# A change to a kernel

A Trainium2 kernel in raw Bass. Each change is traced through the code before it is run; then its result is given, and at the end why.

## The inputs

From the reference program:

~~~python
D_MODEL = 1024
BATCH = 1
SEQ = 256
DEPTH = 1
DEC_BATCH = 8
DEC_SEQ = 8
PAST_LEN = 2048
PAGE_SIZE = 128
GLA_HEADS = 4
GLA_DK = D_MODEL // 8
GLA_DV = D_MODEL // 4
GLA_KEY = GLA_HEADS * GLA_DK
GLA_VAL = GLA_HEADS * GLA_DV
GATE_RANK = 16
GATE_NORMALIZER = 16.0
GLA_CHUNK = 64
RMS_EPS = 1e-6
POOL_GROUPS = 4
POOL_WIDTH = D_MODEL // 2
POOL_GC = POOL_WIDTH // POOL_GROUPS
POOL_WINDOWS = (2, 4, 8, 16)
POOL_WMAX = 16
POOL_BUF = POOL_WMAX - 1
N_EXPERTS = 32
TOP_K = 4
D_FF = D_MODEL
SWIGLU_LIMIT = 7.0
GLU_ALPHA = 1.702
MOE_BLOCK = 128
LN_EPS = 1e-5
DEEPNORM_ALPHA = (2.0 * DEPTH) ** 0.25
DEEPNORM_BETA = (8.0 * DEPTH) ** -0.25
IN_SIZES = (GLA_KEY, GLA_KEY, GLA_VAL, GATE_RANK, GLA_VAL, POOL_WIDTH, D_MODEL, D_MODEL)
N_IN = sum(IN_SIZES)
kernel_name = 'gla_pool_gated_moe_deepnorm_step'
~~~

The reference program's inputs, by name, type and shape:

~~~text
x_prompt: float32 [1, 256, 1024]
x_sample: float32 [8, 8, 1024]
state_gla: float32 [1, 8, 4, 128, 256]
state_pool: float32 [1, 8, 15, 512]
w_in: float32 [1, 1024, 5648]
w_gk2: float32 [1, 16, 512]
b_gk: float32 [1, 512]
gla_norm_w: float32 [1, 256]
w_branch_gla: float32 [1, 1024, 1024]
w_pool_grp: float32 [1, 4, 128, 128]
pool_scale: float32 [1, 512]
w_branch_pool: float32 [1, 512, 1024]
b_gates: float32 [1, 2048]
w_out: float32 [1, 1024, 1024]
ln1_g: float32 [1, 1024]
ln1_b: float32 [1, 1024]
w_router: float32 [1, 1024, 32]
b_router: float32 [1, 32]
w_gu: float32 [1, 32, 1024, 2048]
b_gu: float32 [1, 32, 2048]
w_down: float32 [1, 32, 1024, 1024]
b_down: float32 [1, 32, 1024]
ln2_g: float32 [1, 1024]
ln2_b: float32 [1, 1024]
~~~

## The kernel

This version passes the check below. Parts that the changes do not touch are left out, as marked.

~~~python
from contextlib import ExitStack
import concourse.bass as bass
from concourse import mybir
D = 1024
KC = D // 128
NP, B, L = 256, 8, 8
NS = B * L
NT = NP + NS
HEADS, DK, DV = 4, 128, 256
C = 64
PBUF = 15
NE, TOPK = 32, 4
CAP = 64
# ... lines 14 to 27 left out
WIDE = 2 * UNIT
# ... lines 29 to 37 left out
UP_UNITS, DOWN_UNITS = KC // 2, KC // 4
# ... lines 39 to 132 left out
RES = 3840
# ... lines 134 to 137 left out
SLOT_T = 8376
WS = 8696
# ... lines 140 to 143 left out
MX = 14336
RT = 14344
ACTT = 14848
LISTS = ACTT
U1 = 15360
BDR = 15872
GWT = 16896
# ... lines 151 to 153 left out
SAMPLE_T = MX + 184
def build(nc, x_p, x_s, state_gla, state_pool, w_gk2, w_grp,
# ... lines 156 to 163 left out
    with ExitStack() as ctx:
        def sem(name):
            return ctx.enter_context(nc.semaphore(name))
        f32r = mybir.dt.float32r
        with nc.sbuf_tensor("under_x", [128, G], f32), nc.sbuf_tensor("x_alone", [128, KC * NT], f32) as x_alone:
            pass
        with nc.sbuf_tensor("arena_r", [128, ARENA], f32r) as ar_r, \
                nc.sbuf_tensor("ring_r", [128, MORE_AT, UNIT], f32r) as ring_r:
            pass
        ar = ctx.enter_context(nc.sbuf_tensor("arena", [128, ARENA], f32))
        ring = ctx.enter_context(nc.sbuf_tensor("ring", [128, MORE_AT, UNIT], f32))
        with nc.sbuf_tensor("alone_r", [128, WIDE], f32r) as alone_r:
            pass
        alone = ctx.enter_context(nc.sbuf_tensor("alone", [128, WIDE], f32))
# ... lines 178 to 180 left out
        ps = [ctx.enter_context(nc.psum_tensor(f"bank{i}", [128, 512], f32)) for i in range(8)]
        def reg(at, n, *dims, p=128, p0=0):
            v = ar[p0:p0 + p, at:at + n]
            if len(dims) == 1:
                v = v.rearrange("p (a b) -> p a b", a=dims[0])
            if len(dims) == 2:
                v = v.rearrange("p (a b c) -> p a b c", a=dims[0], b=dims[1])
            return v
# ... lines 189 to 207 left out
        xr = reg(VR, 3 * D, 3)
# ... lines 209 to 227 left out
        up_pad = reg(BB, 4 * (PBUF + NP), 4)
# ... lines 229 to 238 left out
        pool_out_s = ar[0:NS, SS:SS + 512]
        ln1 = (reg(KR, D), reg(BB, D))
        ln2 = (alone[:, 0:D], alone[:, D:2 * D])
        ln2_both = (alone[:, 2 * D:2 * D + 512], alone[:, 2 * D + 512:3 * D])
# ... lines 243 to 247 left out
        bdn_rows = ar[0:3 * NE, BDR:BDR + D]
        bdn_parts = ar_r[0:3 * NE, RES:RES + D]
        gw3 = reg(SLOT_T, 9 * NE, 3, 3)
        gwt = ar_r[0:3 * NE, GWT:GWT + NT]
# ... lines 252 to 255 left out
        y = reg(Y, 3 * D, 3)
        hrow = y
        h_parts = ([ar_r[:, HIGH_H + t * D:HIGH_H + (t + 1) * D] for t in range(3)],
                   [ar_r[:, at:at + D] for at in (LOW0, LOW1, LOW2)])
# ... lines 260 to 263 left out
        actt = reg(ACTT, 512, KC)
# ... lines 265 to 269 left out
        res_parts = (ar_r[:, RES:RES + D], ar_r[:, BDR:BDR + D])
        slot_t = (ar_r[:, SLOT_T:SLOT_T + NT], ar_r[:, GWT:GWT + NT])
        slot_w = reg(WS, 2)
# ... lines 273 to 281 left out
        st6 = reg(MISC, 12, 2)
        mv = reg(MISC + 12, 2)
        rstd = reg(MISC + 14, 1)
        eps_rms = reg(MISC + 16, 1)
        eps_ln = reg(MISC + 17, 1)
        idxf = reg(MISC + 22, 8)
        sm = reg(MISC + 30, 3 * TOPK, 3)
# ... lines 289 to 294 stand in the diff
        top24 = ar[0:1, LISTS + 4 * NID:LISTS + 4 * NID + RANKS]
        low = ar[0:1, LISTS + 4 * NID + RANKS:LISTS + 4 * NID + 2 * RANKS]
        filled = {i: sem(f"slot{i}_filled") for i in [*range(RING), *range(RING, MORE_AT + MORE, 2)]}
        bank_full = [sem(f"bank{i}_full") for i in range(8)]
        bank_free = [sem(f"bank{i}_free") for i in range(8)]
        x_in = [sem(f"x_in{i}") for i in range(2)]
        alone_in = sem("alone_in")
# ... lines 302 to 372 left out
        ln2_packed = sem("ln2_packed")
        last_down = sem("last_down")
        out_high = sem("out_high")
        out_ready = sem("out_ready")
        last_pieces = sem("last_pieces")
# ... lines 378 to 399 left out
        res_high = sem("res_high")
# ... lines 401 to 405 left out
        slot_ready = sem("slot_ready")
        up_used = sem("up_used")
        down_used = sem("down_used")
# ... lines 409 to 500 left out
        ex = [ps[(i + EX0) % 8] for i in range(8)]
        held = [(ex[5], ex[6]), (ex[7], ex[0])]
        both = ex[1]
# ... lines 504 to 507 left out
        def _(sp):
# ... lines 509 to 542 left out
            def wait_used(n, m=None):
# ... lines 544 to 547 left out
                sp.wait_ge(up_used if was_up else down_used, count)
# ... lines 549 to 561 left out
            for n, after in FIRST_UNITS:
                if after is not None:
                    sp.wait_ge(*full(after))
# ... lines 565 to 589 left out
            with sp.If(count > 0):
                with sp.Fori(0, count) as b:
                    e = sp.value_load(later[0:1, 1, ds(b, 1)], min_val=0, max_val=NE - 1)
                    sp.wait_ge(down_used, b * DOWN_UNITS + NE * DOWN_UNITS)
                    for j in range(EXP_UNITS):
                        load_unit(j < UP_UNITS, e, j if j < UP_UNITS else j - UP_UNITS, LATER_AT + j)
            for t, half, done, count in ((0, 0, y_final_0, 1), (1, 0, y_final, 1), (1, 1, y_final, 2), (0, 1, y_final_0, 2)):
                f0 = half * 512
                sp.wait_ge(done, count)
                sp.dma_start(y_p[0, t * 128:(t + 1) * 128, f0:f0 + 512], y[:, t, f0:f0 + 512]).then_inc(y_stored, 16)
            sp.wait_ge(y_final, 3)
            sp.dma_start(y_s.rearrange("b s d -> (b s) d")[:, 0:512], y[0:NS, 2, 0:512]).then_inc(y_stored, 16)
# ... lines 602 to 605 left out
        def _(pool):
# ... lines 607 to 640 left out
            pool.dma_start(ln1[0], ln1_g[0:1, :].broadcast_to([128, D])).then_inc(ln1_in, 16)
            pool.dma_start(ln1[1], ln1_b[0:1, :].broadcast_to([128, D])).then_inc(ln1_in, 16)
            pool.wait_ge(*full(("lg", 1)))
            pool.dma_start(lists, c_lists).then_inc(late_in, 16)
            for i in range(3):
                pool.dma_start(bdn_rows[i * NE:(i + 1) * NE, :], b_down[0, :, :]).then_inc(bdn_in, 16)
            pool.dma_start(y[NS:NS + 1, 2, :], ln2_g[0:1, :]).then_inc(ln2_in, 16)
            pool.dma_start(y[NS + 32:NS + 33, 2, :], ln2_b[0:1, :]).then_inc(ln2_in, 16)
            pool.wait_ge(ln2_kept, 4)
            for i in range(4):
# ... lines 651 to 656 stand in the diff
            pool.wait_ge(y_gained, 1)
            nc.gpsimd.tensor_tensor(first, first, ln2[1][:, 0:512], ALU.add).then_inc(y_final_0, 1)
            pool.wait_ge(whitened, 2)
            nc.gpsimd.tensor_tensor(second, second, ln2[0][:, 512:], ALU.mult).then_inc(gained, 1)
            pool.wait_ge(stored, 16 * 2)
            pool.wait_ge(ln2_in, 32)
        @block.tensor
        def _(pe):
# ... lines 665 to 673 left out
            def weights_times(kind, i, rhs, chunks=KC, per_unit=2, between=None):
# ... lines 675 to 678 left out
                f0 = (i % per_unit) * 128
                for c in range(chunks):
                    if between is not None:
                        between(c)
                    for a, b in THREE:
                        last = mm(o[:, 0:NT], w[a][:, c, f0:f0 + 128], rhs[b][:, c, :],
# ... lines 685 to 740 left out
            def samples_times(kind, s, acts, counted=None):
                name = (kind + "s", s)
                o = claim(name)
                for c in range(KC):
                    if counted is not None:
                        pe.wait_ge(counted, c + 1)
                    for side in range(2):
                        w = unit(kind, 2 * s + side).rearrange("p (c n) -> p c n", c=KC)
                        last = mm(o[side * NS:(side + 1) * NS, 0:256], acts[c][:, NP:NT], w[:, c, :],
# ... lines 750 to 782 left out
            for h in range(HEADS):
# ... lines 784 to 806 left out
                for vc in range(2):
                    o = outs[vc]
                    f0 = h * DV + vc * 128
# ... lines 810 to 812 left out
                    for c in range(1, NP // C):
                        last = mm(o[:, c * C:(c + 1) * C], sp_st[:, h % 2, c - 1, vc * 128:(vc + 1) * 128],
                                  q[:, h, c * C:(c + 1) * C], start=False, stop=c == NP // C - 1,
                                  skip_group_check=True)
# ... lines 817 to 863 left out
            def turn_h(t, h_count):
                n = TILES[t][1]
                for half in range(2):
                    pe.wait_ge(h_ready, h_count + half)
                    o = claim(("ht", t, half))
                    for c in range(4):
                        f0 = (4 * half + c) * 128
# ... lines 871 to 891 left out
            def turn_block(j):
                pe.wait_ge(freed(("out", j, 1)), NO[("out", j, 1)] // 8 + 1)
                o = claim(("xb", j))
                for c in range(2):
                    f0 = j * 256 + c * 128
# ... lines 897 to 910 left out
            def last_rows(half):
                mm(ex[(6, 5)[half]][:, :], oh1, hrow[:, 1, half * 512:(half + 1) * 512], start=False, stop=True,
                   skip_group_check=True).then_inc(gathered, 1)
# ... lines 914 to 986 left out
            def gather_four(half):
                for c in range(4):
                    f0 = (4 * half + c) * 128
# ... lines 990 to 1002 left out
            def expert_up(where, block, gathers=None, between=(), after=(1, 3)):
                for j in range(UP_UNITS):
                    if gathers is not None and j % 2 == 0:
                        pe.wait_ge(xgt_ready, 2 * gathers - 1 + j // 2)
                    pos, landing = where(j)
                    pe.wait_ge(*landing)
                    w = slot_view(pos).rearrange("p (c n) -> p c n", c=2)
                    for c in range(2):
                        for i in range(2):
                            for side in range(2):
                                last = mm(ex[i][side * CAP:(side + 1) * CAP, :],
                                          xgt[:, 2 * j + c, block * CAP:(block + 1) * CAP],
                                          w[:, c, i * D + side * 512:i * D + (side + 1) * 512],
                                          start=j == 0 and c == 0, stop=j == UP_UNITS - 1 and c == 1)
                    last.then_inc(up_used, 1)
                    if between and j in after:
                        between[after.index(j)]()
            def turn_up(idx):
                pe.wait_ge(hg_ready, idx + 1)
                for c in range(4):
                    nc.tensor.transpose(ex[2][:, c * 128:(c + 1) * 128], hg[:, c * 128:(c + 1) * 128], ident)
                pe.wait_ge(hu_ready, idx + 1)
                for c in range(4):
                    last = nc.tensor.transpose(ex[3][:, c * 128:(c + 1) * 128], hu[:, c * 128:(c + 1) * 128], ident)
                last.then_inc(turned, 1)
            def expert_down(idx, where, between=None):
                pe.wait_ge(act_ready, idx + 1)
                for j in range(DOWN_UNITS):
# ... lines 1031 to 1033 left out
                    for c in range(4):
                        for side in range(2):
                            last = mm(ex[4][side * CAP:(side + 1) * CAP, :], actt[:, 4 * j + c, :],
                                      w[:, c, side * 512:(side + 1) * 512], start=j == 0 and c == 0,
                                      stop=j == DOWN_UNITS - 1 and c == 3)
                    last.then_inc(down_used, 1)
                    if j == 0 and between is not None:
                        between()
            def units(is_up, e, m=None):
                def where(j):
                    n = UNIT_SEQ[(is_up, e, j)]
                    return place(n), landed(n, m)
                return where
            def scatter(pair, of_quad, blocks, part):
                pe.wait_ge(res_ready, blocks)
                pe.wait_ge(slot_ready, pair + 1)
                for i in range(3 * part, 3 * part + 3):
                    t, half = i // 2, i % 2
                    t0 = (0, 128, NT - 128)[t]
                    if i >= 3:
                        pe.wait_ge(added, pair * 6 + i - 2)
                    for a in range(2):
                        last = mm(ex[5 + i % 3][:, :], slot_t[of_quad][:, t0:t0 + 128],
                                  res_parts[a][:, half * 512:(half + 1) * 512], start=a == 0, stop=a == 1)
                    last.then_inc(pieces, 1)
# ... lines 1059 to 1065 left out
            def down_bias(part):
# ... lines 1067 to 1070 left out
                for i in range(3 * part, 3 * part + 3):
                    t0 = (0, 128, NT - 128)[i // 2]
                    f0 = i % 2 * 512
                    if i >= 3:
                        pe.wait_ge(yb_used, i - 2)
                    mm(ex[5 + i % 3][:, :], gwt[:, t0:t0 + 128], bdn_parts[:, f0:f0 + 512],
                       start=True, stop=True).then_inc(yb_full, 1)
            def spread_row(i):
                p0 = NS + 32 * i
# ... lines 1080 to 1084 left out
                for half in range(2):
                    at = CONST + CST["ones"][0]
                    mm(ex[6 + half][:, :], ar[p0:p0 + 1, at:at + 128], y[p0:p0 + 1, 2, half * 512:(half + 1) * 512],
# ... lines 1088 to 1092 left out
            def down_by_columns(j):
# ... lines 1094 to 1100 left out
                for c in range(4):
                    if j == 3 and c == 2:
                        pe.wait_ge(tail_in[2], 16)
                    for side in range(2):
                        last = mm(ex[2 + half][side * CAP:(side + 1) * CAP, 0:256], g1[:, 4 * part + c, :],
                                  w[:, c, side * 256:(side + 1) * 256], start=part == 0 and c == 0, stop=part == 1 and c == 3)
                if part:
# ... lines 1108 to 1123 stand in the diff
                turn_up(e)
                expert_up(units(True, 4 * q + 1, m), 1,
                          between=[turn_weights, lambda: down_bias(0)] if first else [lambda: scatter(2 * quad - 1, 1, e, 0), lambda: scatter(2 * quad - 1, 1, e, 1)])
                if first:
                    expert_down(e, units(False, 4 * q, m), between=lambda: down_bias(1))
                    pe.wait_ge(yb_used, 6)
                    pe.wait_ge(ident_rows, 1)
# ... lines 1131 to 1134 left out
                else:
                    pe.wait_ge(added, 12 * quad - 2)
                    expert_down(e, units(False, 4 * q, m), between=lambda: turn_slots(0))
# ... lines 1138 to 1141 left out
                if first:
                    expert_up(units(True, 2), 2, gathers=2, between=[gather_rest], after=(1,))
                elif m is None:
                    expert_up(units(True, 4 * q + 2), 2, between=[lambda: spread_row(0), lambda: spread_row(1)], after=(0, 2))
                else:
                    expert_up(units(True, 4 * q + 2, m), 2)
                pe.wait_ge(res_ready, e + 1)
                pe.wait_ge(slot_ready, 2 * quad + 1)
                expert_down(e + 1, units(False, 4 * q + 1, m), between=lambda: turn_slots(1))
            def second_pair(q, m=None):
                quad = q if m is None else m + q
                e = 4 * quad + 2
                turn_up(e)
                pe.wait_ge(slot_ready, 2 * quad + 2)
                expert_up(units(True, 4 * q + 3, m), 3,
                          between=[lambda: scatter(2 * quad, 0, e, 0), lambda: scatter(2 * quad, 0, e, 1)])
                def gather_first():
                    pe.wait_ge(onehot_ready, quad + 3)
                    pe.wait_ge(added, 12 * quad + 6)
                    gather_four(0)
                expert_down(e, units(False, 4 * q + 2, m), between=gather_first)
                pe.wait_ge(xgt_ready, 2 * quad + 5)
                gather_four(1)
                turn_up(e + 1)
                expert_up(units(True, 4 * q + 4, m), 0, gathers=quad + 3)
                pe.wait_ge(res_ready, e + 1)
                expert_down(e + 1, units(False, 4 * q + 3, m))
            def final_pair():
                pair, e = NE // 2 - 1, NE - 2
# ... lines 1171 to 1177 stand in the diff
                pe.wait_ge(act_ready, e + 2)
                for j in range(3):
                    down_by_columns(j)
# ... lines 1181 to 1189 stand in the diff
            pe.wait_ge(h_ready, 6)
            last_rows(1)
            released(2)
            turn_rows(0)
            released(3)
            turn_rows(1)
            released(0)
            released(1)
            expert_up(units(True, 0), 0, gathers=1, between=[count_tokens], after=(0,))
# ... lines 1199 to 1209 left out
            with pe.If(count > 0):
                pe.sem_inc(pieces, 6)
                with pe.Fori(0, count) as loop:
# ... lines 1213 to 1217 left out
                    expert_up(lambda j: (LATER_AT + j, landed_later(LATER_AT + j, b)), 0, gathers=b + NE // 4 + 2)
                    turn_up(b + NE)
                    expert_down(b + NE, lambda j: (LATER_AT + UP_UNITS + j, landed_later(LATER_AT + UP_UNITS + j, b)))
                    scatter(b + NE // 2, 0, b + NE + 1, 0)
                    scatter(b + NE // 2, 0, b + NE + 1, 1)
# ... lines 1223 to 1225 left out
        def _(act):
# ... lines 1227 to 1232 left out
            def high_part(n, half):
                act.wait_ge(filled[n % RING], 16 * (n // RING + 1))
                raw, hi, _ = parts(n)
                A(half_of(hi, half), half_of(raw, half), ACT.Copy).then_inc(high_ready, 1)
# ... lines 1237 to 1240 left out
            for i in range(4):
                act.wait_ge(x_in[i // 2], 16)
                A(xt[0][:, 2 * i:2 * i + 2, :], x_raw[:, 2 * i:2 * i + 2, :], ACT.Copy).then_inc(xt_high, 1)
            high_part(0, 1)
            act.wait_ge(small_in, 16 * 3)
            A(wlr_high_part, wlr.unsqueeze(2).broadcast_to([128, KC, 4, 16]), ACT.Copy).then_inc(wlr_made, 1)
# ... lines 1247 to 1249 left out
            A(x_pair[:, :, 0:NS], xt[0][:, :, NP:NT], ACT.Copy).then_inc(x_pair_high, 1)
            for i in range(4):
                act.wait_ge(*full(("k", i)))
                A(k[:, i, :], bank(("k", i))[:, 0:NT], ACT.Copy).then_inc(freed(("k", i)), 1)
                high_after(("k", i))
            act.wait_ge(*full(("lr",)))
            A(lrt, bank(("lr",))[0:32, 0:NT], ACT.Copy).then_inc(lr_ready, 1)
            act.wait_ge(lr_ready, 1)
            act.sem_inc(freed(("lr",)), 1)
            for i in range(4):
                act.wait_ge(*full(("q", i)))
                A(q[:, i, :], bank(("q", i))[:, 0:NT], ACT.Copy, scale=float(DK) ** -0.5)\
# ... lines 1262 to 1265 left out
            link(A(ee[:, :, :], ee[:, :, :], ACT.Exp, scale=-1.0))
# ... lines 1267 to 1269 left out
            def keep_v(j):
                for t, (t0, n) in enumerate(TILES):
                    act.wait_ge(*full(("v", j, t)))
                    A(v[0:n, t, j * 256:(j + 1) * 256], bank(("v", j, t))[128 - n:, 0:256], ACT.Copy)\
# ... lines 1274 to 1277 left out
            A(qe[:, :, :], bb[:, :, :], ACT.Exp, scale=1.0 / 16).then_inc(exp_ready, 1)
            A(ke[:, :, :], bb[:, :, :], ACT.Exp, scale=-1.0 / 16).then_inc(exp_ready, 1)
            A(eb[:, :, :], ee[:, :, :], ACT.Exp, scale=1.0 / 16).then_inc(exp_ready, 1)
            A(bl[:, :, :], bl[:, :, :], ACT.Exp, scale=1.0 / 16).then_inc(exp_ready, 1)
            for j in range(1, 4):
                keep_v(j)
            for t, (t0, n) in enumerate(TILES):
                act.wait_ge(*full(("kt", t)))
                A(klt[:, t, :] if t < 2 else klt_s[0:NS, :], bank(("kt", t))[0:n, :], ACT.Copy).then_inc(klt_ready, 1)
# ... lines 1287 to 1292 left out
            for h in range(HEADS):
# ... lines 1294 to 1304 left out
                for vc in range(2):
                    act.wait_ge(*full(("o", h, vc)))
                    A(sq[:, vc, :], bank(("o", h, vc))[:, 0:NT], ACT.Square).then_inc(sq_ready, 1)
                    A(ot[:, 2 * h + vc, :], bank(("o", h, vc))[:, 0:NT], ACT.Copy).then_inc(freed(("o", h, vc)), 1)
# ... lines 1309 to 1316 left out
                A(rms, bank(("rms", h))[:, 0:NT], ACT.Sqrt, bias=eps_rms, scale=1.0 / DV)\
# ... lines 1318 to 1321 left out
            for half in range(2):
                A(o_parts[0][:, 4 * half:4 * half + 4, :], ot[:, 4 * half:4 * half + 4, :], ACT.Copy).then_inc(o_high, 1)
            act.wait_ge(pads_zero, 1)
            for i in range(4):
                act.wait_ge(*full(("u", i)))
                A(up_pad[:, i, PBUF:], bank(("u", i))[:, 0:NP], ACT.Copy)
                A(us_pad[:, i, :, PBUF:], bank(("u", i))[:, NP:NT].rearrange("p (b s) -> p b s", s=L), ACT.Copy)\
# ... lines 1329 to 1335 left out
            for name, dst, n in ((("up",), pool_out_p, PBUF), (("us",), pool_out_s, NS)):
                act.wait_ge(*full(name))
                A(dst, bank(name)[0:n, :], ACT.Copy).then_inc(pool_out_ready, 1)
# ... lines 1339 to 1348 left out
            for g in range(4):
                act.wait_ge(*full(("grp", g)))
                A(pg[0][:, g, :], bank(("grp", g))[:, 0:NT], ACT.Copy, scale=cols[:, 22 + g:23 + g])\
# ... lines 1352 to 1356 left out
            def turned_h(t):
                t0, n = TILES[t]
                for half in range(2):
                    act.wait_ge(*full(("ht", t, half)))
                    A(ot[:, 4 * half:4 * half + 4, t0:t0 + n],
                      bank(("ht", t, half))[:, 0:4 * n].rearrange("p (c n) -> p c n", n=n), ACT.Copy)\
# ... lines 1363 to 1371 left out
            for j in range(4):
                act.wait_ge(*full(("xb", j)))
                A(ot[:, 2 * j:2 * j + 2, 128:256], bank(("xb", j))[:, 0:256].rearrange("p (c n) -> p c n", n=128), ACT.Copy)\
# ... lines 1375 to 1379 left out
            def keep_pair(pair, count):
                s0 = pair * 128
                for half in range(2):
                    act.wait_ge(gathered, 2 * count - 1 + half)
                    A(xgt[:, 4 * half:4 * half + 4, s0:s0 + 128], ex[6 + half][:, :].rearrange("p (c s) -> p c s", s=128),
                      ACT.Copy).then_inc(xgt_ready, 1)
            def keep_half(pair, half, count):
                s0 = pair * 128
                act.wait_ge(gathered, 2 * count - 1 + half)
                A(xgt[:, 4 * half:4 * half + 4, s0:s0 + 128], ex[6 + half][:, :].rearrange("p (c s) -> p c s", s=128),
                  ACT.Copy).then_inc(xgt_ready, 1)
            def keep_four(half, count):
                act.wait_ge(gathered, 2 * count - 1 + half)
                for i in range(2):
                    c0 = 4 * half + 2 * i
                    last = A(xgt[:, c0:c0 + 2, :], ex[6 + i][:, :].rearrange("p (c s) -> p c s", s=256), ACT.Copy)
                last.then_inc(xgt_ready, 1)
            def keep_slots(pair, count, experts, last=False):
                act.wait_ge(slots_turned, count)
                for half, e in enumerate(experts):
                    p0 = half * CAP
                    A(slot_w[p0:p0 + CAP, pair:pair + 1], ex[5][p0:p0 + CAP, ds(NT + e, 1)], ACT.Copy)
# ... lines 1402 to 1407 stand in the diff
                    act.wait_ge(act_ready, idx)
                act.wait_ge(up_used, (idx + 1) * UP_UNITS)
                A(hg, ex[0][:, :], ACT.Copy).then_inc(hg_ready, 1)
            def swish(idx):
                act.wait_ge(gate_ready, idx + 1)
                A(sg[:, :, :], g1[:, :, :], ACT.Sigmoid, scale=GLU_ALPHA).then_inc(swish_ready, 1)
            def keep_output(idx, pair, half, count):
                act.wait_ge(slot_ready, count)
                act.wait_ge(down_used, (idx + 1) * DOWN_UNITS)
                p0 = half * CAP
                for side in range(2):
                    last = A(res_parts[0][p0:p0 + CAP, side * 512:(side + 1) * 512],
                             ex[4][side * CAP:(side + 1) * CAP, :], ACT.Copy, scale=slot_w[p0:p0 + CAP, pair:pair + 1])
                last.then_inc(res_high, 1)
            def quad_of_blocks(quad, first=False, last=False):
                e = quad * 4
# ... lines 1424 to 1429 left out
                keep_slots(0, quad * 2 + 1, (e, e + 1))
                keep_output(e, 0, 0, quad * 2 + 1)
                if not first:
                    swish(e + 1)
                if last:
                    for i in range(4):
                        act.wait_ge(ln2_spread, i + 1)
                        A(alone[:, i * 512:(i + 1) * 512], ex[6 + i % 2][:, :], ACT.Copy).then_inc(ln2_kept, 1)
                keep_gate(e + 2)
                keep_slots(1, quad * 2 + 2, (e + 2, e + 3), last)
                keep_output(e + 1, 0, 1, quad * 2 + 1)
                swish(e + 2)
                keep_gate(e + 3)
                if last:
                    act.wait_ge(added, 6 * (NE // 2 - 1))
                    for i, (out, n, t, half) in enumerate(HELD):
                        if i == 3:
                            act.wait_ge(hg_ready, NE)
                        elif i == 4:
# ... lines 1449 to 1462 stand in the diff
                    keep_four(1, quad + 3)
                    swish(e + 3)
                    keep_gate(e + 4)
                    keep_output(e + 3, 1, 1, quad * 2 + 2)
            for i, t in enumerate(ORDER):
                n = TILES[t][1]
# ... lines 1469 to 1471 left out
            A(xg_rows[:, 0:4, :], ex[6][:, :].rearrange("p (c n) -> p c n", n=128), ACT.Copy).then_inc(rows_kept[0], 1)
            for half in range(2):
                act.wait_ge(rows_turned, half + 1)
                A(xgt[:, 4 * half:4 * half + 4, 0:128], ex[2 + half][:, :].rearrange("p (c s) -> p c s", s=128),
                  ACT.Copy).then_inc(xgt_ready, 1)
            act.wait_ge(bdn_in, 48)
            A(bdn_parts, bdn_rows, ACT.Copy).then_inc(bdn_made, 1)
            keep_gate(0)
            quad_of_blocks(0, first=True)
            with act.Fori(1, NE // 4 - 1) as quad:
                quad_of_blocks(act.snap(quad))
            quad_of_blocks(NE // 4 - 1, last=True)
# ... lines 1484 to 1490 stand in the diff
                    e = act.value_load(later[0:1, 1, ds(b, 1)], min_val=0, max_val=NE - 1)
                    keep_pair(0, b + NE // 4 + 2)
                    keep_slots(0, b + NE // 2 + 1, (e,))
                    keep_gate(b + NE)
                    swish(b + NE)
                    keep_output(b + NE, 0, 0, b + NE // 2 + 1)
            for t in range(3):
# ... lines 1498 to 1502 left out
                for half in range(2):
                    A(y[:, 0, half * 512:(half + 1) * 512], held[0][half][:, :], ACT.Identity,
                      scale=rstd2[:, 0:1], bias=shift).then_inc(whitened, 1)
            act.wait_ge(y_final, 3)
            act.dma_start(y_s.rearrange("b s d -> (b s) d")[:, 512:], y[NS:, 2, 0:512]).then_inc(y_stored, 16)
        @block.vector
        def _(dve):
# ... lines 1510 to 1515 left out
            def low_part(n, half):
                dve.wait_ge(high_ready, 2 * n + half)
                raw, hi, lo = parts(n)
                V.tensor_tensor(half_of(lo, half), half_of(raw, half), half_of(hi, half), ALU.subtract)\
# ... lines 1520 to 1526 left out
            for i in range(4):
                dve.wait_ge(xt_high, i + 1)
                V.tensor_tensor(xt[1][:, 2 * i:2 * i + 2, :], x_raw[:, 2 * i:2 * i + 2, :], xt[0][:, 2 * i:2 * i + 2, :],
                                ALU.subtract).then_inc(xt_ready, 1)
            low_part(0, 1)
            dve.wait_ge(wlr_made, 1)
            V.tensor_tensor(wlr_low_part, wlr.unsqueeze(2).broadcast_to([128, KC, 4, 16]), wlr_high_part, ALU.subtract)\
# ... lines 1534 to 1537 left out
            V.tensor_copy(x_pair[:, :, NS:], xt[1][:, :, NP:NT]).then_inc(x_pair_low, 1)
# ... lines 1539 to 1554 left out
            link(V.scalar_tensor_tensor(bb[:, :, :], bb[:, :, :], 0.0, ee[:, :, :], ALU.min, ALU.subtract))
            dve.wait_ge(starts_in, 16)
            link(V.tensor_tensor_scan(reg(EE, HEADS * NT), starts, reg(BB, HEADS * NT), 0.0, ALU.mult, ALU.add))
            for t, n in ((0, C), (1, L)):
                cum, dif, rest = by_chunk(ee, t), by_chunk(bb, t), by_chunk(bl, t)
                shape = list(cum.shape)
                V.tensor_tensor(dif, cum, cum[:, :, :, n // 2:n // 2 + 1].broadcast_to(shape), ALU.subtract)
                last = V.tensor_tensor(rest, cum[:, :, :, n - 1:n].broadcast_to(shape), cum, ALU.subtract)
            last.then_inc(diff_ready, 1)
            def both_halves(j):
                dve.wait_ge(v_half, j + 1)
                part = v[0:NS, 2, j * 256:(j + 1) * 256]
                V.tensor_tensor(part, bank(("v", j, 2))[0:NS, 0:256], part, ALU.add).then_inc(freed(("v", j, 2)), 1)
# ... lines 1568 to 1594 left out
            V.tensor_tensor(klt_s[NS:, :], bank(("kt", 2))[0:NS, :], klt_s[0:NS, :], ALU.subtract).then_inc(kls_ready, 1)
# ... lines 1596 to 1658 left out
            for half in range(2):
                dve.wait_ge(o_high, half + 1)
                V.tensor_tensor(o_parts[1][:, 4 * half:4 * half + 4, :], ot[:, 4 * half:4 * half + 4, :],
                                o_parts[0][:, 4 * half:4 * half + 4, :], ALU.subtract).then_inc(o_split, 1)
# ... lines 1663 to 1684 left out
            for g in range(4):
# ... lines 1686 to 1700 left out
                V.scalar_tensor_tensor(po[:, g, NP:NT].rearrange("p (b s) -> p b s", s=L), cs[:, :, PBUF:], w,
                                       us_pad[:, g, :, PBUF:], ALU.mult, ALU.subtract).then_inc(po_ready, 1)
# ... lines 1703 to 1706 left out
            for g in range(4):
                dve.wait_ge(*full(("grp", g)))
                dve.wait_ge(pg_high, g + 1)
                V.scalar_tensor_tensor(pg[1][:, g, :], bank(("grp", g))[:, 0:NT], cols[:, 22 + g:23 + g], pg[0][:, g, :],
                                       ALU.mult, ALU.subtract).then_inc(pg_ready, 1)
# ... lines 1712 to 1728 left out
            def scaled(dst, n, scale, bias, done):
                for half in range(2):
                    d = dst[:, half * 512:(half + 1) * 512]
                    V.scalar_tensor_tensor(d, d, scale, bias[0:n, half * 512:(half + 1) * 512],
                                           ALU.mult, ALU.add).then_inc(done, 1)
# ... lines 1734 to 1789 left out
            for s in range(2):
                dve.wait_ge(*full(("outs", s)))
                for side in range(2):
                    j = 2 * s + side
                    part = xr[0:NS, 2, j * 256:(j + 1) * 256]
                    last = V.scalar_tensor_tensor(part, part, ALPHA, bank(("outs", s))[side * NS:(side + 1) * NS, 0:256],
# ... lines 1796 to 1798 left out
                stats(xr[0:NS, 2, :], NS, s)
            link(centred(xr[0:NS, 2, :], hrow[0:NS, 2, :], NS, 1, ln1[0], rstd[0:NS]))
            scaled(hrow[0:NS, 2, :], NS, rstd[0:NS], ln1[1], h_ready)
# ... lines 1802 to 1807 left out
            for t in range(2):
                for j in range(4):
# ... lines 1810 to 1818 left out
                    if j == 0:
                        V.memset(msk[NS:, 2, :], 0.0).then_inc(mask_ready, 1)
# ... lines 1821 to 1833 left out
            V.scalar_tensor_tensor(hrow[:, 1, 0:512], xr[:, 1, 0:512], mv[:, 0:1], ln1[0][:, 0:512], ALU.subtract, ALU.mult)
# ... lines 1835 to 1837 left out
            link(V.scalar_tensor_tensor(hrow[:, 1, 512:], xr[:, 1, 512:], mv[:, 0:1], ln1[0][:, 512:], ALU.subtract, ALU.mult))
# ... lines 1839 to 1841 left out
            for e in range(2):
                last = V.tensor_scalar(oh1[:, e * CAP:(e + 1) * CAP], cst("iota64"), rank[:, 1, e:e + 1], None, ALU.is_equal)
# ... lines 1844 to 1848 left out
            for e in range(2):
                last = V.tensor_scalar(onehot[:, 0, 1, e * CAP:(e + 1) * CAP], cst("iota64"), rank[:, 1, e:e + 1], None,
                                       ALU.is_equal)
            last.then_inc(onehot_ready, 1)
            def make_onehot(col, pair):
                out = onehot[:, pair, :, :].rearrange("p t (h s) -> p t h s", h=2)
                return V.tensor_tensor(out, cst("iota64").unsqueeze(1).unsqueeze(1).broadcast_to([128, 3, 2, CAP]),
                                       rank[:, :, ds(col, 2)].unsqueeze(3).broadcast_to([128, 3, 2, CAP]), ALU.is_equal)
            def make_later(col):
                return V.tensor_tensor(onehot[:, 0, :, 0:CAP], cst("iota64").unsqueeze(1).broadcast_to([128, 3, CAP]),
                                       rank[:, :, ds(col, 1)].broadcast_to([128, 3, CAP]), ALU.is_equal)
            def keep_up(idx):
                if not (isinstance(idx, int) and idx == 0):
                    dve.wait_ge(act_ready, idx)
                dve.wait_ge(up_used, (idx + 1) * UP_UNITS)
                V.tensor_copy(hu, ex[1][:, :]).then_inc(hu_ready, 1)
            def gated(idx, e, base, out=actt):
                dve.wait_ge(turned, idx + 1)
                for i, dst in ((0, g1), (1, u1)):
                    bias = bgu[:, 8 * i:8 * i + 8, ds(e, 1)].rearrange("p (h c) a -> p h c a", h=2)
                    V.tensor_tensor(dst.rearrange("p (h c) s -> p h c s", h=2),
                                    ex[2 + i][:, :].rearrange("p (c h s) -> p h c s", h=2, s=CAP),
                                    bias.broadcast_to([128, 2, 4, CAP]), ALU.add).then_inc(blk, 1)
# ... lines 1872 to 1876 left out
                dve.wait_ge(gate_ready, idx + 1)
                V.scalar_tensor_tensor(u1[:, :, :], u1[:, :, :], 1.0, g1[:, :, :], ALU.add, ALU.mult).then_inc(blk, 1)
                dve.wait_ge(blk, base + 4)
                dve.wait_ge(swish_ready, idx + 1)
                V.tensor_tensor(out[:, :, :], u1[:, :, :], sg[:, :, :], ALU.mult).then_inc(act_ready, 1)
            def add_pieces(pair, part):
                for i in range(3 * part, 3 * part + 3):
                    t, half = i // 2, i % 2
                    n = TILES[t][1]
# ... lines 1886 to 1895 stand in the diff
                                                  ALU.mult, ALU.subtract)
                last.then_inc(res_ready, 1)
            def keep_weights():
                dve.wait_ge(*full(("gwt",)))
                link(V.tensor_copy(gwt, bank(("gwt",))[0:3 * NE, 0:NT]))
                V.tensor_tensor(gwt[2 * NE:, :], bank(("gwt",))[2 * NE:3 * NE, 0:NT], gwt[2 * NE:, :], ALU.subtract)\
                    .then_inc(gwt_ready, 1)
                dve.wait_ge(gwt_ready, 1)
                dve.sem_inc(freed(("gwt",)), 1)
            def start_output():
                for i in range(6):
                    t, f0 = i // 2, i % 2 * 512
                    n = TILES[t][1]
                    dve.wait_ge(yb_full, i + 1)
                    V.scalar_tensor_tensor(y[0:n, t, f0:f0 + 512], hrow[0:n, t, f0:f0 + 512], ALPHA,
                                           ex[5 + i % 3][128 - n:, :], ALU.mult, ALU.add).then_inc(yb_used, 1)
            def first_stats():
                for t in range(2):
                    dve.wait_ge(last_pieces, t + 1)
                    V.bn_stats(st_last[:, t, 0, :], held[t][0][:, :])
            def quad_of_blocks(quad, first=False, last=False):
                e = quad * 4
# ... lines 1918 to 1920 left out
                else:
                    add_pieces(quad * 2 - 1, 0)
                keep_up(e + 1)
                if first:
                    start_output()
                    gated(e + 1, e + 1, e * 4 + 4)
                    low_output(e, 0, 0)
                else:
                    add_pieces(quad * 2 - 1, 1)
                    low_output(e, 0, 0)
                    gated(e + 1, e + 1, e * 4 + 4)
                keep_up(e + 2)
                low_output(e + 1, 0, 1)
                gated(e + 2, e + 2, e * 4 + 8)
                if not last:
                    dve.wait_ge(slots_turned, quad * 2 + 2)
                    make_onehot(e + 4, 0)
                    make_onehot(e + 6, 1).then_inc(onehot_ready, 1)
                add_pieces(quad * 2, 0)
                keep_up(e + 3)
                add_pieces(quad * 2, 1)
                if not last:
# ... lines 1943 to 1959 stand in the diff
            dve.wait_ge(gathered, 2)
            V.tensor_copy(xg_rows[:, 4:8, :], ex[5][:, :].rearrange("p (c n) -> p c n", n=128)).then_inc(rows_kept[1], 1)
            for p in range(1, PASSES):
                last = V.tensor_scalar(rank[:, :, p * NE:(p + 1) * NE], rank[:, :, 0:NE], -float(CAP * p), None, ALU.add)
            link(last)
            split_h(2, 1)
            dve.wait_ge(soft4, 3)
# ... lines 1967 to 1988 left out
            for part in gw_parts:
                last = V.memset(part[NS:, 2, :].bitcast(f32), 0.0)
            last.then_inc(gw_step, 1)
            dve.wait_ge(gw_step, 1)
            for t, (t0, n) in enumerate(TILES):
                last = V.tensor_tensor(gw_parts[1][0:n, t, :], gw[0:n, t, :], gw_parts[0][0:n, t, :], ALU.subtract)
            last.then_inc(gw_step, 1)
            dve.wait_ge(bdn_made, 1)
            V.tensor_tensor(bdn_parts[NE:2 * NE, :], bdn_rows[NE:2 * NE, :], bdn_parts[NE:2 * NE, :], ALU.subtract)\
# ... lines 1998 to 2017 left out
            V.memset(sample_t.bitcast(f32), 0.0).then_inc(sides_zero, 1)
            keep_up(0)
            quad_of_blocks(0, first=True)
            with dve.Fori(1, NE // 4 - 1) as quad:
                quad_of_blocks(dve.snap(quad))
            quad_of_blocks(NE // 4 - 1, last=True)
            count = dve.value_load(n_later[0:1, 0:1], min_val=0, max_val=RANKS)
            with dve.If(count > 0):
                dve.wait_ge(slots_turned, NE // 2)
                dve.wait_ge(last_pieces, 5)
# ... lines 2028 to 2030 left out
                V.memset(onehot[:, 0, :, CAP:].bitcast(f32), 0.0)
                for part in res_parts:
                    V.memset(part[CAP:, :].bitcast(f32), 0.0)
                with dve.Fori(0, count) as loop:
# ... lines 2035 to 2041 left out
                    low_output(b + NE, 0, 0)
                    add_pieces(b + NE // 2, 0)
                    add_pieces(b + NE // 2, 1)
                V.memset(res_parts[1][CAP:, 0:8].bitcast(f32), 0.0).then_inc(later_done, 1)
                dve.wait_ge(held_again, 1)
                first_stats()
            for t in range(2):
                dve.wait_ge(last_pieces, 3 + t)
                link(V.bn_stats(st_last[:, t, 1, :], held[t][1][:, :]))
# ... lines 2051 to 2056 left out
            dve.wait_ge(last_pieces, 5)
# ... lines 2058 to 2061 left out
            def over(t, half):
                f0 = half * 512
                src, gain = (held[t][half], ln2[0][:, f0:f0 + 512]) if t < 2 else (both, ln2_both[0])
                return V.scalar_tensor_tensor(y[:, t, f0:f0 + 512], src[:, :], mv_last[:, t, 0:1], gain, ALU.subtract, ALU.mult)
            def finished(t, half):
                f0 = half * 512
                V.scalar_tensor_tensor(y[:, t, f0:f0 + 512], y[:, t, f0:f0 + 512], rstd2[:, t:t + 1],
                                       ln2[1][:, f0:f0 + 512] if t < 2 else ln2_both[1], ALU.mult, ALU.add).then_inc(y_final, 1)
            dve.wait_ge(ln2_packed, 4)
# ... lines 2071 to 2085 left out
def laid_out(given):
# ... lines 2087 to 2093 left out
    units = []
# ... lines 2095 to 2132 left out
~~~

## The check

Each version is built for the chip and then run in the instruction-level simulator with its race detector on. The run must end, and the outputs must be finite and agree with the reference within bounds. A version can fail by a data race, a semaphore race, a deadlock, NaN or inf, wrong values, a read of memory that it has not written, or a refusal by the build. The simulator fills memory that was never written with NaN and refuses most reads of bytes that still belong to an earlier tile.

## Change 1, to the kernel above

~~~diff
--- before.py
+++ after.py
@@ -289,6 +289,9 @@
         rsum = reg(MISC + 42, 3)
         rstd2 = reg(MISC + 45, 3)
         sample_t = ar_r[:, SAMPLE_T:SAMPLE_T + 3 * NS]
+        res_full = reg(ACTT, 512)
+        slot_t_full = alone[:, 3 * D:3 * D + NT]
+        sample_t_full = alone[:, 3 * D + NT:3 * D + NT + 3 * NS]
         st_last = reg(MX + 128, 36, 3, 2)
         mv_last = reg(MX + 164, 6, 3)
         shift = reg(MX + 170, 1)
@@ -651,6 +654,8 @@
                 rows = slice(i % 2 * NS, (i % 2 + 1) * NS)
                 nc.gpsimd.tensor_copy(ln2_both[i // 2][rows, :], ln2[i // 2][rows, i % 2 * 512:(i % 2 + 1) * 512])                    .then_inc(ln2_packed, 1)
                 pool.wait_ge(ln2_packed, i + 1)
+            nc.gpsimd.memset(sample_t_full[:, 0:NS], 0.0)
+            nc.gpsimd.memset(sample_t_full[:, 2 * NS:], 0.0).then_inc(ln2_packed, 1)
             first, second = y[:, 0, 0:512], y[:, 0, 512:]
             pool.wait_ge(whitened, 1)
             nc.gpsimd.tensor_tensor(first, first, ln2[0][:, 0:512], ALU.mult).then_inc(y_gained, 1)
@@ -1108,16 +1113,24 @@
                     last.then_inc(last_down, 1)
                     pe.wait_ge(last_down, half + 1)
                     pe.sem_inc(down_used, 1)
-            def last_scatter(half):
+            def scatter_first_half():
                 for a, done in ((0, out_high), (1, out_ready)):
-                    pe.wait_ge(done, 2 * half + 2)
+                    pe.wait_ge(done, 2)
                     for t in range(3):
-                        bank_t = held[t][half] if t < 2 else both
-                        w = slot_t[1][:, t * 128:(t + 1) * 128] if t < 2 else sample_t[:, (1 - half) * NS:(1 - half) * NS + 128]
-                        last = mm(bank_t[:, :], w, res_parts[a][:, half * 512:(half + 1) * 512],
-                                  start=False, stop=a == 1, skip_group_check=True)
-                        if a == 1 and (t < 2 or half == 1):
+                        bank_t = held[t][0] if t < 2 else both
+                        w = slot_t[1][:, t * 128:(t + 1) * 128] if t < 2 else sample_t[:, NS:NS + 128]
+                        last = mm(bank_t[:, :], w, res_parts[a][:, 0:512], start=False, stop=a == 1, skip_group_check=True)
+                        if a == 1 and t < 2:
                             last.then_inc(last_pieces, 1)
+            def scatter_second_half():
+                pe.wait_ge(out_high, 3)
+                pe.wait_ge(out_ready, 3)
+                pe.wait_ge(ln2_packed, 5)
+                for t in range(3):
+                    bank_t = held[t][1] if t < 2 else both
+                    w = slot_t_full[:, t * 128:(t + 1) * 128] if t < 2 else sample_t_full[:, 0:128]
+                    mm(bank_t[:, :], w, res_full, start=False, stop=True, skip_group_check=True)\
+                        .then_inc(last_pieces, 1)
             def first_pair(q, m=None, first=False):
                 quad = q if m is None else m + q
                 e = 4 * quad
@@ -1171,7 +1184,7 @@
                 turn_up(e)
                 pe.wait_ge(slot_ready, pair + 1)
                 pe.wait_ge(ln2_kept, 4)
-                expert_up(units(True, e + 1), 3, between=[lambda: scatter(pair - 1, 0, e, 0), lambda: scatter(pair - 1, 0, e, 1)], after=(1, 2))
+                expert_up(units(True, e + 1), 3, between=[lambda: scatter(pair - 1, 0, e, 0), lambda: scatter(pair - 1, 0, e, 1)], after=(0, 1))
                 pe.wait_ge(act_ready, e + 1)
                 turn_up(e + 1)
                 expert_down(e, units(False, e))
@@ -1181,9 +1194,9 @@
                 pe.wait_ge(res_ready, e + 1)
                 pe.wait_ge(seeded, 6)
                 pe.wait_ge(sides_zero, 1)
-                last_scatter(0)
+                scatter_first_half()
                 down_by_columns(3)
-                last_scatter(1)
+                scatter_second_half()
             pe.wait_ge(oh1_ready, 1)
             pe.wait_ge(h_ready, 5)
             last_rows(0)
@@ -1402,6 +1415,8 @@
                 if last:
                     act.wait_ge(sides_zero, 1)
                     A(sample_t[:, NS:2 * NS], ex[5][:, NP:NT], ACT.Copy)
+                    A(sample_t_full[:, NS:2 * NS], ex[5][:, NP:NT], ACT.Copy)
+                    A(slot_t_full, ex[5][:, 0:NT], ACT.Copy)
                 A(slot_t[pair], ex[5][:, 0:NT], ACT.Copy).then_inc(slot_ready, 1)
             def keep_gate(idx):
                 if not (isinstance(idx, int) and idx == 0):
@@ -1449,14 +1464,18 @@
                             act.wait_ge(hu_ready, NE)
                         A(out, y[0:n, t, half * 512:(half + 1) * 512], ACT.Copy).then_inc(seeded, 1)
                     swish(e + 3)
-                    keep_output(e + 2, 1, 0, quad * 2 + 2)
+                    act.wait_ge(slot_ready, quad * 2 + 2)
+                    act.wait_ge(down_used, (e + 3) * DOWN_UNITS)
+                    A(res_parts[0][0:CAP, 0:512], ex[4][0:CAP, :], ACT.Copy, scale=slot_w[0:CAP, 1:2])
+                    A(res_full[0:CAP, :], ex[4][CAP:, :], ACT.Copy, scale=slot_w[0:CAP, 1:2]).then_inc(res_high, 1)
                     A(rstd, eps_ln, ACT.Sqrt)
-                    for half in range(2):
-                        act.wait_ge(last_down, half + 1)
-                        for side in range(2):
-                            f0 = half * 512 + side * 256
-                            A(res_parts[0][CAP:, f0:f0 + 256], ex[2 + half][side * CAP:(side + 1) * CAP, 0:256],
-                              ACT.Copy, scale=slot_w[CAP:, 1:2]).then_inc(out_high, 1)
+                    act.wait_ge(last_down, 1)
+                    for side in range(2):
+                        f0 = side * 256
+                        A(res_parts[0][CAP:, f0:f0 + 256], ex[2][side * CAP:(side + 1) * CAP, 0:256],
+                          ACT.Copy, scale=slot_w[CAP:, 1:2]).then_inc(out_high, 1)
+                    act.wait_ge(last_down, 2)
+                    A(res_full[CAP:, 0:256], ex[3][0:CAP, 0:256], ACT.Copy, scale=slot_w[CAP:, 1:2]).then_inc(out_high, 1)
                 else:
                     keep_four(0, quad + 3)
                     keep_output(e + 2, 1, 0, quad * 2 + 2)
@@ -1484,7 +1503,7 @@
             act.wait_ge(lists_ready, 1)
             count = act.value_load(n_later[0:1, 0:1], min_val=0, max_val=RANKS)
             with act.If(count > 0):
-                act.wait_ge(out_ready, 4)
+                act.wait_ge(out_ready, 3)
                 act.sem_inc(res_high, 1)
                 with act.Fori(0, count) as loop:
                     b = act.snap(loop)
@@ -1886,10 +1905,10 @@
                     dve.wait_ge(pieces, pair * 6 + i + 1)
                     piece = y[0:n, t, half * 512:(half + 1) * 512]
                     V.tensor_tensor(piece, piece, ex[5 + i % 3][128 - n:, :], ALU.add).then_inc(added, 1)
-            def low_output(idx, pair, half):
+            def low_output(idx, pair, half, sides=2):
                 dve.wait_ge(res_high, idx + 1)
                 p0 = half * CAP
-                for side in range(2):
+                for side in range(sides):
                     f0 = side * 512
                     last = V.scalar_tensor_tensor(res_parts[1][p0:p0 + CAP, f0:f0 + 512], ex[4][side * CAP:(side + 1) * CAP, :],
                                                   slot_w[p0:p0 + CAP, pair:pair + 1], res_parts[0][p0:p0 + CAP, f0:f0 + 512],
@@ -1943,17 +1962,17 @@
                     low_output(e + 2, 1, 0)
                 gated(e + 3, e + 3, e * 4 + 12, out=g1 if last else actt)
                 if last:
-                    low_output(e + 2, 1, 0)
-                    for half in range(2):
-                        for side in range(2):
-                            f0 = half * 512 + side * 256
-                            dve.wait_ge(out_high, 2 * half + side + 1)
-                            V.scalar_tensor_tensor(res_parts[1][CAP:, f0:f0 + 256],
-                                                   ex[2 + half][side * CAP:(side + 1) * CAP, 0:256],
-                                                   slot_w[CAP:, 1:2], res_parts[0][CAP:, f0:f0 + 256],
-                                                   ALU.mult, ALU.subtract).then_inc(out_ready, 1)
-                        if half == 0:
-                            first_stats()
+                    low_output(e + 2, 1, 0, sides=1)
+                    for side in range(2):
+                        f0 = side * 256
+                        dve.wait_ge(out_high, side + 1)
+                        V.scalar_tensor_tensor(res_parts[1][CAP:, f0:f0 + 256], ex[2][side * CAP:(side + 1) * CAP, 0:256],
+                                               slot_w[CAP:, 1:2], res_parts[0][CAP:, f0:f0 + 256],
+                                               ALU.mult, ALU.subtract).then_inc(out_ready, 1)
+                    first_stats()
+                    dve.wait_ge(last_down, 2)
+                    V.tensor_scalar(res_full[CAP:, 256:], ex[3][CAP:, 0:256], slot_w[CAP:, 1:2], None, ALU.mult)\
+                        .then_inc(out_ready, 1)
                 else:
                     keep_up(e + 4)
                     low_output(e + 3, 1, 1)
~~~

### Trace

1. The hunks in order.
 - Names: `res_full` is arena columns 14848..15360. `slot_t_full` is `alone` 3072..3392 and `sample_t_full` is `alone` 3392..3584.
 - Pool: two memsets of `sample_t_full` sides, the second incrementing `ln2_packed` to 5.
 - PE: `last_scatter` becomes `scatter_first_half` (f32r, two parts) and `scatter_second_half` (one fp32 matmul per tile, waiting for `out_high` 3, `out_ready` 3, `ln2_packed` 5).
 - PE: the `scatter(pair - 1, ...)` calls move from `after=(1, 2)` to `(0, 1)`, and the two call sites are renamed.
 - ACT: two extra copies from `ex[5]`. `keep_output(e + 2, ...)` is inlined, with side 1 going to `res_full`. The column outputs become three ops.
 - ACT: the later branch waits for `out_ready` 3 instead of 4.
 - DVE: `low_output` gets `sides`. The last block's second half becomes one `tensor_scalar` from `ex[3][CAP:, 0:256]`.

2. Does `res_full` overlap live data? `actt = reg(ACTT, 512, KC)` is exactly the same bytes. Its last reader before the write is `expert_down(e, ...)` with e = 30. ACT writes `res_full[0:CAP]` after `down_used >= (e+3)*DOWN_UNITS`, with e = 28, so 31*2 = 62. PE reaches 62 exactly when expert 30's two down units are done. The next activation goes to `g1` (`out=g1 if last`), and `u1` starts at 15360, just past the end. The ACT and DVE writes at rows CAP and up wait for `last_down` 2, which is later still. The bytes are free.

3. Does the content match? `ex[4]` rows 0..63 hold columns 0..511 of slots 0..63, and rows 64..127 hold columns 512..1023. `res_full[0:CAP]` takes `ex[4][CAP:]`, scaled by `slot_w[0:CAP, 1:2]`, as the old side 1 did. For slots 64..127 the second half sits in `ex[3]`: rows 0..63 are columns 512..767 and rows 64..127 are 768..1023. They go to `res_full[CAP:, 0:256]` and `[CAP:, 256:]`. All 128x512 elements are written once, by three ops.

4. Who orders them before PE reads? ACT's `out_high` goes 1, 2 (half 0), then 3, and `res_full[0:CAP]` was completed earlier on ACT's strict FIFO. DVE's `out_ready` goes 1, 2, then 3. PE waits for 3 of each. `low_output(..., sides=1)` still increments `res_ready` once, giving 31 = `e + 1`, the value PE waits for. `res_parts[1][0:CAP, 0:512]` is written and columns 512.. are not, and `scatter_first_half` reads only `0:512`.

5. `slot_t_full` bytes: could weights still occupy `alone` 3072..3584? An up unit is two chunks of 2048, so 4096 columns, and `WIDE` is 4096. `ln2` and `ln2_both` already take 0..3071. The lines that map weight units onto `alone` are left out. If the first unit spans 0..4095, the passing code must have retired it before the `ln2` copies. ACT writes `slot_t_full` after its four `ln2_kept` copies, in the same stream. Pool's memsets follow `pool.wait_ge(ln2_kept, 4)`. Whether a tail load lands at 3072 and up is in omitted lines; nothing printed puts one there.

6. `sample_t_full` contents: PE reads `[:, 0:128]`, which is zeros in 0..63 and samples in 64..127. The old half 1 read `sample_t[:, 0:128]`, the same layout. Half 0 reads `sample_t[:, NS:NS + 128]`, as `(1 - 0) * NS` gave. Zeros: the first memset carries no increment. The Trainium skill's GPSIMD page says a Pool instruction completes when all eight cores are done, and each core takes its share of instructions in order. The second memset's increment therefore covers the first. The samples come before `slot_ready` 16, on which PE waits in `final_pair`.

7. Is `ln2_packed` at 5 ambiguous? Pool waits for 1..4 before the fifth increment is issued, DVE waits for 4, and PE for 5. Only Pool increments, in order. No wait can be met by the wrong increment.

8. Counts of `last_pieces`: the first half gives 1 and 2, the second 3, 4, 5. `first_stats` waits for 1 and 2, the later stats for `3 + t`, then 5. All are met, and each value names the same bank as before: `ex[5]`, `ex[7]`, then `ex[6]`, `ex[0]`, `ex[1]`.

9. Deadlock at the tail? PE runs columns 0, 1 (`last_down` 1) and 2, then waits for `out_high` 2 and `out_ready` 2. ACT produces both after `last_down` 1, and DVE follows. DVE's `first_stats` needs only the first scatter. PE then runs column 3 (`last_down` 2), ACT and DVE give 3 and 3, and the second scatter runs. No cycle.

10. Scatter moved to after j = 0 and 1. Pair 14 needs `res_ready` 30, which comes from `low_output(e + 1, 0, 1)`. DVE reaches that after `keep_up(30)`, whose up units precede `final_pair`. Part 1 waits for `added` 85, 86, 87. These come from `add_pieces(14, 0)`, placed before `keep_up(31)`, so it needs only part 0 and `gated(30)`. `gated(30)` needs `turn_up(30)`, already issued. Banks `ex[5..7]` were released by `slot_ready` 16 and `ln2_kept` 4. The earlier point is safe.

11. `ex[3]` is now read by ACT (rows 0..63) and DVE (rows 64..127) with nothing between them, where `out_high` used to order them. Is this a bank conflict? The skill's PSUM page puts collisions at bank x 32-partition quadrant, and measured different quadrants of one bank as clean. Quadrants 0, 1 and 2, 3 are disjoint. The SBUF outputs are disjoint columns.
 - `ex[4]`: ACT reads both sides before `res_high`, and DVE reads side 0 after it.
 - `ex[2]`: still ordered by `out_high`.

12. Operand legality: both operands of the new matmuls are fp32 views, as in `last_rows` and `expert_up`. 128x512 fp32 fills one bank. `start=False` adds onto bits set by the earlier full-width matmuls in `ex[6]`, `ex[0]` and `ex[1]`. `tensor_scalar(..., None, op)` follows a printed form, with one PSUM input and an SBUF pointer scalar on the output's partitions. Pool touches SBUF only.

13. Later branch: ACT waits for `out_ready` 3, the new maximum. `sem_inc(res_high, 1)` lifts 31 to 32 as before. DVE rewrites `actt` only after `last_pieces` 5, past every `res_full` read. PE rewrites `ex[2]` and `ex[3]` only after waiting for 3 and 3. Two-sided `low_output` resumes by its default. Any wait for 4 in omitted lines is not visible.

14. Numerics: fp32 times exact 0/1 selectors replaces the high plus low pair, at no less precision.

15. No fault follows from the printed lines. The riskiest new access is the unordered ACT/DVE pair on `ex[3]`, closed by `ex[3][0:CAP, ...]` against `ex[3][CAP:, ...]` in different quadrants. Next is `alone` beyond 3072, closed as far as visible by `pool.wait_ge(ln2_kept, 4)` and ACT's own order. The forecast is a pass.

Verdict before the run: it passes the check (chance of passing: 79 in 100).

### Result

The version passed the check.

## Why change 1 passed

A near version read memory that it had not written, or went out of bounds:

~~~text
RuntimeError: Attempt to read data for sbuf tensor arena (id: 10) accessed memory that's potentially conflicting with
  - arena_r (line 170, 
~~~

From that version to this one (the hunks that bear on the fault; 3 others are left out):

~~~diff
--- before.py
+++ after.py
@@ -290,7 +290,7 @@
         rstd2 = reg(MISC + 45, 3)
         sample_t = ar_r[:, SAMPLE_T:SAMPLE_T + 3 * NS]
-        res_full = reg(RES, D)
-        slot_t_full = reg(GWT, NT)
-        sample_t_full = reg(SAMPLE_T, 3 * NS)
+        res_full = reg(ACTT, 512)
+        slot_t_full = alone[:, 3 * D:3 * D + NT]
+        sample_t_full = alone[:, 3 * D + NT:3 * D + NT + 3 * NS]
         st_last = reg(MX + 128, 36, 3, 2)
         mv_last = reg(MX + 164, 6, 3)
@@ -655,4 +655,6 @@
                 nc.gpsimd.tensor_copy(ln2_both[i // 2][rows, :], ln2[i // 2][rows, i % 2 * 512:(i % 2 + 1) * 512])                    .then_inc(ln2_packed, 1)
                 pool.wait_ge(ln2_packed, i + 1)
+            nc.gpsimd.memset(sample_t_full[:, 0:NS], 0.0)
+            nc.gpsimd.memset(sample_t_full[:, 2 * NS:], 0.0).then_inc(ln2_packed, 1)
             first, second = y[:, 0, 0:512], y[:, 0, 512:]
             pool.wait_ge(whitened, 1)
@@ -1124,8 +1126,9 @@
                 pe.wait_ge(out_high, 3)
                 pe.wait_ge(out_ready, 3)
+                pe.wait_ge(ln2_packed, 5)
                 for t in range(3):
                     bank_t = held[t][1] if t < 2 else both
                     w = slot_t_full[:, t * 128:(t + 1) * 128] if t < 2 else sample_t_full[:, 0:128]
-                    mm(bank_t[:, :], w, res_full[:, 512:], start=False, stop=True, skip_group_check=True)\
+                    mm(bank_t[:, :], w, res_full, start=False, stop=True, skip_group_check=True)\
                         .then_inc(last_pieces, 1)
             def first_pair(q, m=None, first=False):
@@ -1413,4 +1416,6 @@
                     act.wait_ge(sides_zero, 1)
                     A(sample_t[:, NS:2 * NS], ex[5][:, NP:NT], ACT.Copy)
+                    A(sample_t_full[:, NS:2 * NS], ex[5][:, NP:NT], ACT.Copy)
+                    A(slot_t_full, ex[5][:, 0:NT], ACT.Copy)
                 A(slot_t[pair], ex[5][:, 0:NT], ACT.Copy).then_inc(slot_ready, 1)
             def keep_gate(idx):
~~~

The risk was the name of the bytes. `scatter_second_half` reads its operands as fp32, while `slot_t`, `sample_t` and `res_parts` are written through `ar_r`, the tensor `arena_r` over the same bytes as `arena`.

The near version had `slot_t_full = reg(GWT, NT)` and `sample_t_full = reg(SAMPLE_T, 3 * NS)`, which are `arena` names on bytes last written through `arena_r`. Its message refuses a read of `arena` as conflicting with `arena_r`. The message names no operand. The likely one is `slot_t_full`, the weights of the first matmul of that half. The lines that wrote the old `res_full[:, 512:]` are not printed, so it is not ruled out.

This version gives each operand writers under the name it is read by:
- `A(slot_t_full, ex[5][:, 0:NT], ACT.Copy)` fills `alone` 3072..3391.
- `A(sample_t_full[:, NS:2 * NS], ...)` and the two Pool memsets fill `alone` 3392..3583.
- `res_full = reg(ACTT, 512)` has the bytes and the tensor of `actt`, and three ops fill it.

`pe.wait_ge(ln2_packed, 5)` orders the memsets before the read, and `slot_ready` 16 orders the copies.

The rule is inferred from the message and from the repair: for most reads in the simulator, bytes must be read under the tensor name that last wrote them. In the near version `slot_ready` already ordered the slot bytes, so its fault is the name. Its behaviour on a chip is not run.

The trace in hindsight. The forecast was right. Steps 2 to 6 decided it: they name the writers of `res_full`, `slot_t_full` and `sample_t_full` and the waits before the reads. What they lack is the rule itself. Step 12 says "both operands of the new matmuls are fp32 views" and never asks whether `arena` and `alone` bytes were last written under those names, though the listed writers show that they were.

Step 5 rested on left-out lines for the weight units placed in `alone`, and step 13 for any remaining wait for 4. The pass settles the first doubt for the checker. It settles the second only as far as the run entered the `count > 0` branches, which the printed lines do not show. Step 11's ACT and DVE reads of `ex[3]` stand on different quadrants: 0 and 1 against 2 and 3.

To carry over. When a change rereads as fp32 what was written through an f32r tensor over the same bytes, check for each new operand that every byte is written under the tensor name it is read by, and that a wait orders each of those writers.
